# A change to a kernel

A Trainium2 kernel in Tile for eight cores. Each change is traced through the code before it is run; then its result is given, and at the end why.

## The inputs

From the reference program:

~~~python
D_MODEL = 2048
BATCH = 1
SEQ = 1024
DEPTH = 1
CHUNK = 64
EPS = 1e-6
D_A = D_MODEL // 2
A_HEADS = 8
A_DK = D_A // A_HEADS
A_DV = D_A // A_HEADS
D_B = D_MODEL // 2
CONV_W = 3
N_BRANCH = 2
IN_SIZES = (D_A, D_A, D_A, D_A, D_B, D_B, D_B, D_B)
IN_COLS = sum(IN_SIZES)
kernel_name = "hgrn2_shortconv_gated_hybrid"
_drawn_inputs = setup_float32
def setup_float32(seed: int = 0) -> dict:
    key = jax.random.key(0)
    ks = jax.random.split(key, 16)
    f32 = jnp.float32
    nrm = lambda k, shape, scale: (jax.random.normal(k, shape, f32) * scale)
    return {
        "x": nrm(ks[0], (BATCH, SEQ, D_MODEL), 1.0),
        "c": nrm(ks[1], (BATCH, D_MODEL), 1.0),
        "w_ada": nrm(ks[2], (DEPTH, D_MODEL, 3 * D_MODEL), D_MODEL ** -0.5),
        "b_ada": nrm(ks[3], (DEPTH, 3 * D_MODEL), 0.02),
        "g_pre": 1.0 + nrm(ks[4], (DEPTH, D_MODEL), 0.02),
        "w_in": nrm(ks[5], (DEPTH, D_MODEL, IN_COLS), D_MODEL ** -0.5),
        "lb_logits": nrm(ks[6], (DEPTH + 1, D_A), 0.1),
        "g_head_a": 1.0 + nrm(ks[7], (DEPTH, A_DV), 0.02),
        "conv_w": nrm(ks[8], (DEPTH, CONV_W, D_B), CONV_W ** -0.5),
        "conv_b": nrm(ks[9], (DEPTH, D_B), 0.02),
        "w_up_a": nrm(ks[10], (DEPTH, D_A, D_MODEL), D_A ** -0.5),
        "w_up_b": nrm(ks[11], (DEPTH, D_B, D_MODEL), D_B ** -0.5),
        "w_merge": nrm(ks[12], (DEPTH, D_MODEL, N_BRANCH * D_MODEL), D_MODEL ** -0.5),
        "b_merge": nrm(ks[13], (DEPTH, N_BRANCH * D_MODEL), 0.02),
        "w_o": nrm(ks[14], (DEPTH, D_MODEL, D_MODEL), D_MODEL ** -0.5),
        "g_post": 1.0 + nrm(ks[15], (DEPTH, D_MODEL), 0.02),
    }
def setup_float32(seed=0):
    import zlib
    import numpy as np
    out = dict(_drawn_inputs(seed))
    spreads = {}
    factors = {'g_pre': 3.018,
     'lb_logits': 3.998,
     'g_head_a': 64.0,
     'conv_b': 37.842,
     'b_merge': 8.0,
     'g_post': 14.766}
    for name, (base, spread) in spreads.items():
        noise = np.random.default_rng([zlib.crc32(name.encode()), seed]).standard_normal(out[name].shape)
        drawn = base * np.exp(spread * noise) if base else spread * noise
        out[name] = __import__('jax').numpy.asarray(drawn.astype(out[name].dtype))
    for name, factor in factors.items():
        out[name] = (out[name] * factor).astype(out[name].dtype)
    return out
def setup_inputs():
    return {k: jnp.asarray(v).astype(jnp.bfloat16) for k, v in setup_float32(0).items()}
~~~

## The kernel

This version passes the check below.

~~~python
from concourse import mybir
import concourse.bass as bass
from concourse.libnrt import ArmIdentity, get_fabric
from concourse.masks import make_identity
BF = mybir.dt.bfloat16
F32 = mybir.dt.float32
U16 = mybir.dt.uint16
A = mybir.AluOpType
AF = mybir.ActivationFunctionType
G = [list(range(8))]
EPS = 1e-6
D = 2048
KT = 16
def input_shard_spec():
    ax = ("core_a", "core_b", "hbm")
    return {
        "w_up_a": (None, None, ax),
        "w_up_b": (None, None, ax),
        "g_head_a": (None, None),
    }
def kernel(tc, ins, outs):
    nc = tc.nc
    out = outs[0]
    x = ins["x"][0]
    w_ada = ins["w_ada"][0]
    w_in = ins["w_in"][0]
    w_merge = ins["w_merge"][0]
    w_o = ins["w_o"][0]
    pid = nc.sync.partition_id()
    with tc.sbuf_pool(name="sb", bufs=1) as sb, tc.sbuf_pool(name="wk", bufs=1) as wk, \
            tc.psum_pool(name="ps", bufs=1) as pp:
        def slot(i, shape, name, dt=BF):
            return sb.tile(shape, dt, name=name, tag=f"t{i}")
        def big(name, shape=None, dt=F32):
            return pp.tile(shape or [128, 512], dt, name=name, tag="big", bufs=4)
        def tr(name, shape, dt):
            return pp.tile(shape, dt, name=name, tag="tr", bufs=2)
        def sc(name, shape, dt=F32):
            return pp.tile(shape, dt, name=name, tag="sc", bufs=1)
        def ob(name, shape, dt=F32):
            return pp.tile(shape, dt, name=name, tag="ob", bufs=1)
        nosync = mybir.DependencyInfo(mybir.DependencyClass.NoSync, mybir.DependencyReason.DATA)
        sync = mybir.DependencyInfo(mybir.DependencyClass.Sync, mybir.DependencyReason.DATA)
        last = {}
        def keep(key, one):
            if key in last:
                tc.add_manual_dep(one.ins, last[key].ins.name, nosync, reason="issue order")
            last[key] = one
            return one
        def ld(out, in_):
            return keep("ld", nc.sync.dma_start(out=out, in_=in_))
        def ln_exp_tables():
            tc.add_manual_dep(nc.scalar.preload_act_table_set("natural_log_exp_and_others").ins, last["act"].ins.name, nosync,
                              reason="table order")
        def act(*a, **k):
            return keep("act", nc.scalar.activation(*a, **k))
        last["act"] = nc.scalar.preload_act_table_set("natural_log_exp_and_others")
        vec = sb.tile([16, 128], BF, name="vec")
        vecb = sb.tile([16, 128], BF, name="vecb")
        vecc = sb.tile([4, 128], BF, name="vecc")
        xr = [slot(12, [128, D], "xr0"), slot(13, [128, D], "xr1"), slot(14, [128, 512], "xr2"), slot(18, [128, D], "xr3")]
        nc.scalar.dma_start(out=vec[:, :], in_=ins["c"][0].rearrange("(r p) -> r p", p=128))
        for i in range(2):
            ld(xr[i][:], x[128 * i:128 * i + 128, :])
        ld(vecb[:, :], ins["g_pre"][0].rearrange("(r p) -> r p", p=128))
        ada = [slot(j, [128, 4, 512], f"ada{j}") for j in range(4)]
        ada_v = w_ada.rearrange("(k p) e -> p k e", p=128)
        ld(ada[0][:], ada_v[:, 0:4, bass.ds(pid * 512, 512)])
        ld(vecc[:, :], ins["b_ada"][0][bass.ds(pid * 512, 512)].rearrange("(r p) -> r p", p=128))
        for j in range(1, 4):
            ld(ada[j][:], ada_v[:, 4 * j:4 * j + 4, bass.ds(pid * 512, 512)])
        for g in range(4):
            ld(xr[2][32 * g:32 * g + 32, :], x[256:512, 512 * g:512 * g + 512][bass.ds(pid * 32, 32), :])
        wm = [slot(8 + j, [128, 4, 2, 256], f"wm{j}") for j in range(4)]
        wm_v = w_merge.rearrange("(k p) (b e) -> p k b e", p=128, b=2)
        def after(load, event):
            tc.add_manual_dep(load.ins, event.ins.name, sync, reason="the exchange takes the DMA engines first")
            return load
        def load_wm(j, b):
            return ld(wm[j][:, :, b, :], wm_v[:, 4 * j:4 * j + 4, b, bass.ds(pid * 256, 256)])
        for j in range(2):
            load_wm(j, 0)
        ident = sb.tile([128, 128], BF, name="ident")
        make_identity(nc, ident[:])
        ones = sb.tile([128, 128], BF, name="ones")
        nc.gpsimd.memset(ones[:], 1.0)
        onef = wk.tile([128, 128], F32, name="onef", tag="b")
        nc.gpsimd.memset(onef[:], 1.0)
        eps = sb.tile([128, 1], F32, name="eps")
        nc.vector.memset(eps[:], EPS)
        pm = sb.tile([128, 128], F32, name="pm")
        nc.gpsimd.memset(pm[:], 0.0)
        for s in (-96, -64, -32, 0, 32, 64, 96):
            nc.gpsimd.affine_select(out=pm[:], in_=pm[:], compare_op=A.not_equal, fill=1.0, base=s,
                                    pattern=[[-1, 128]], channel_multiplier=1)
        pmb = sb.tile([128, 128], BF, name="pmb")
        nc.gpsimd.tensor_copy(pmb[:], pm[:])
        def dv(one):
            return keep("dve", one)
        vps = sc("vps", [128, 16], BF)
        nc.tensor.transpose(vps[:], vec[:], ident[0:16, 0:16])
        Vc = sb.tile([128, 16], F32, name="Vc")
        dv(nc.vector.tensor_copy(Vc[:], vps[:]))
        ce = sb.tile([128, 16], F32, name="ce")
        act(ce[:], Vc[:], AF.Exp, scale=-1.0)
        cd = sb.tile([128, 16], F32, name="cd")
        dv(nc.vector.tensor_scalar(cd[:], ce[:], 1.0, None, A.add))
        cr = sb.tile([128, 16], F32, name="cr")
        dv(nc.vector.reciprocal(cr[:], cd[:]))
        cs = sb.tile([128, 16, 2], BF, name="cs")
        dv(nc.vector.tensor_tensor(cs[:, :, 0], cr[:], Vc[:], A.mult))
        c2 = sb.tile([128, 16], F32, name="c2")
        dv(nc.vector.tensor_tensor(c2[:], cr[:], Vc[:], A.mult))
        dv(nc.vector.tensor_tensor(cs[:, :, 1], c2[:], cs[:, :, 0], A.subtract))
        xT = [big(f"xT{j}", [128, 4, 256], BF) for j in range(4)]
        for i in range(2):
            for k in range(KT):
                nc.tensor.transpose(xT[k // 4][:, k % 4, 128 * i:128 * i + 128], xr[i][:, 128 * k:128 * k + 128], ident[:])
        dg = wk.tile([128, 4, 128], F32, name="dg", tag="lf")
        rps = sc("rps", [128, 449])
        Rt = wk.tile([128, 448], F32, name="Rt", tag="th")
        xR = sb.tile([128, KT, 256], F32, name="xR", tag="ys1")
        ss = [sb.tile([128, 1], F32, name=f"xss{i}") for i in range(4)]
        COL = [0, 128, 256, 384]
        ROWS = [128, 128, 128, 64]
        junks = [slot((15, 16, 17, 16)[i], [128, 512 if i == 2 else D], f"junk{i}") for i in range(4)]
        def sq(i):
            rows = ROWS[i]
            junk = junks[i]
            if i != 1:
                act(junk[0:rows, :], xr[i][0:rows, :], AF.Square, accum_out=ss[i][0:rows, :])
            else:
                dv(nc.vector.scalar_tensor_tensor(junk[0:rows, :], xr[i][0:rows, :], 1.0, xr[i][0:rows, :],
                                                  A.mult, A.mult, accum_out=ss[i][0:rows, :]))
        def rstd(i):
            rows = ROWS[i]
            ln = sb.tile([128, 1], F32, name=f"xln{i}")
            total = ss[i]
            if i == 2:
                total = rps[:, 448:449]
                pe(nc.tensor.matmul(total, pm[:], ss[2][:], start=True, stop=True, skip_group_check=True))
                fill(3)
            act(ln[0:rows, :], total[0:rows, :], AF.Ln, scale=1.0 / D, bias=eps[0:rows, :])
            rs = sb.tile([128, 1], F32, name=f"xrs{i}")
            act(rs[0:rows, :], ln[0:rows, :], AF.Exp, scale=-0.5)
            dv(nc.vector.tensor_scalar(dg[0:rows, i, 0:rows], ident[0:rows, 0:rows], rs[0:rows, 0:1], None, A.mult))
            mm = nc.tensor.matmul(rps[:, COL[i]:COL[i] + rows], onef[0:rows, :], dg[0:rows, i, 0:rows], start=True, stop=True,
                                  skip_group_check=True)
            if i >= 2:
                pe(mm)
        def pe(one):
            return keep("pe", one)
        xTo = [tr("xToA", [128, 4, 128], BF), tr("xToB", [128, KT, 64], BF)]
        xRo = [sb.tile([128, KT, 32], F32, name="xRoA", tag="ys0"), slot(15, [128, KT, 64], "xRoB", F32)]
        def own_t(i):
            rows = ROWS[2 + i]
            for k in range(4 if i == 0 else KT):
                pe(nc.tensor.transpose(xTo[i][:, k, :], xr[2 + i][0:rows, 128 * k:128 * k + 128], ident[0:rows, 0:rows]))
        def own_r(i):
            lo, rows = COL[2 + i], ROWS[2 + i]
            dv(nc.vector.tensor_copy(Rt[:, lo:lo + rows], rps[:, lo:lo + rows]))
            if i == 0:
                dv(nc.vector.tensor_tensor(xRo[0][:].rearrange("p (g j) t -> p g j t", g=4),
                                           xTo[0][:].rearrange("p j (g t) -> p g j t", g=4),
                                           Rt[:, lo:lo + 128].rearrange("p (g t) -> p g t", g=4).unsqueeze(2)
                                           .to_broadcast([128, 4, 4, 32]), A.mult))
            else:
                dv(nc.vector.tensor_tensor(xRo[1][:], xTo[1][:],
                                           Rt[:, lo:lo + rows].unsqueeze(1).to_broadcast([128, KT, rows]), A.mult))
        sq(0)
        sq(1)
        rstd(0)
        rstd(1)
        dv(nc.vector.tensor_copy(Rt[:, 0:256], rps[:, 0:256]))
        def xr_part(j):
            dv(nc.vector.tensor_tensor(xR[:, 4 * j:4 * j + 4, :], xT[j][:],
                                       Rt[:, 0:256].unsqueeze(1).to_broadcast([128, 4, 256]), A.mult))
        vpb = ob("vpb", [128, 16], BF)
        nc.tensor.transpose(vpb[:], vecb[:], ident[0:16, 0:16])
        V = sb.tile([128, 16], F32, name="V")
        dv(nc.vector.tensor_copy(V[:], vpb[:]))
        for j in range(4):
            xr_part(j)
        mps = ob("mps", [128, 4, 2])
        for k in range(KT):
            for c in range(4):
                one = nc.tensor.matmul(mps[:, c, :], ada[k // 4][:, k % 4, 128 * c:128 * c + 128], cs[:, k, :],
                                 start=(k == 0 and c == 0), stop=False, skip_group_check=True)
            if k == 0:
                for c in range(4):
                    nc.tensor.matmul(mps[:, c, 0:1], vecc[:], ident[0:4, c:c + 1], start=False, stop=False,
                                     skip_group_check=True)
        pe(one)
        msb = sb.tile([128, 4, 2], F32, name="msb")
        keep("act", nc.scalar.copy(msb[:], mps[:]))
        mymod = sb.tile([128, 4], F32, name="mymod")
        mod_made = nc.gpsimd.tensor_tensor(mymod[:], msb[:, :, 0], msb[:, :, 1], A.add)
        mod = sb.tile([128, 8, 4], F32, name="mod")
        with tc.collective(replica_groups=G, shared_outs=[mod[:]], sems=2) as mc:
            recv, sent = mc.sems
            inc = mc.remote_dma_broadcast_einops(mod[:], mymod[:], remote_sem=recv, repeat="R p f -> S p R f", local_sem=sent)
            mc.wait_inc(recv, inc, acquire=[mod[:]])
        after(load_wm(2, 0), mod_made)
        load_wm(3, 0)
        for j in range(4):
            load_wm(j, 1)
        warm = big("warm")
        def fill(n, w=512):
            for _ in range(n):
                pe(nc.tensor.matmul(warm[:, 0:w], ident[:], ada[3][:, 3, 0:w], start=True, stop=True))
        own_t(0)
        sq(2)
        fill(1)
        fill(1, 256)
        rstd(2)
        modf = mod[:].rearrange("p r f -> p (r f)")
        gs = sb.tile([128, 16], F32, name="gs")
        gs1 = sb.tile([128, 16], F32, name="gs1")
        nc.gpsimd.tensor_scalar(gs1[:], modf[:, 16:32], 1.0, None, A.add)
        nc.gpsimd.tensor_tensor(gs[:], gs1[:], V[:], A.mult)
        hT = [sb.tile([128, 8, KT, 32], BF, name=f"hT{q}", tag=f"H{q}") for q in range(4)]
        h0v = hT[0][:].rearrange("p a b c -> p (a b c)").rearrange("p (k t) -> p k t", t=256)
        for k in range(KT):
            if k in (1, 4, 7):
                nc.gpsimd.tensor_scalar(h0v[:, k, :], xR[:, k, :], gs[:, k:k + 1], modf[:, k:k + 1], A.mult, A.add)
            elif k in (0, 3, 5, 9, 11, 14):
                act(h0v[:, k, :], xR[:, k, :], AF.Identity, scale=gs[:, k:k + 1], bias=modf[:, k:k + 1])
            else:
                dv(nc.vector.tensor_scalar(h0v[:, k, :], xR[:, k, :], gs[:, k:k + 1], modf[:, k:k + 1], A.mult, A.add))
            if k == 6:
                own_r(0)
        hown = sb.tile([128, 3, KT, 32], BF, name="hown", tag="xres")
        ht = wk.tile([128, KT, 32], F32, name="ht", tag="bm")
        nc.gpsimd.tensor_tensor(ht[:], xRo[0][:], gs[:].unsqueeze(2).to_broadcast([128, KT, 32]), A.mult)
        h_made = nc.gpsimd.tensor_tensor(hown[:, 0], ht[:], modf[:, 0:16].unsqueeze(2).to_broadcast([128, KT, 32]), A.add)
        mc.wait_inc(sent, nc.gpsimd.remote_dma_broadcast_local_sem_inc, acquire_for_writing=[mymod[:]], block_collective=True)
        def own_rows():
            own_t(1)
            rstd(3)
            own_r(1)
        def own_h():
            for k in range(KT):
                o, i = hown[:, 1:3, k, :], xRo[1][:, k, :].rearrange("p (q t) -> p q t", q=2)
                if k % 2:
                    act(o, i, AF.Identity, scale=gs[:, k:k + 1], bias=modf[:, k:k + 1])
                else:
                    dv(nc.vector.tensor_scalar(o, i, gs[:, k:k + 1], modf[:, k:k + 1], A.mult, A.add))
        def send_h(qs):
            with tc.collective(replica_groups=G, shared_outs=[hT[q][:] for q in qs], sems=1) as cc:
                (recv,) = cc.sems
                inc = 0
                for q in qs:
                    inc += cc.remote_dma_broadcast_einops(hT[q][:], hown[:, q - 1], remote_sem=recv,
                                                          repeat="R p k t -> S p R k t")
                cc.wait_inc(recv, inc, acquire=[hT[q][:] for q in qs])
        send_h((1,))
        def hk(q, k):
            return h0v[:, k, :] if q == 0 else hT[q][:, :, k, :]
        cmask = sb.tile([128, 4, 128], BF, name="cmask")
        nc.gpsimd.memset(cmask[:], 1.0)
        nc.gpsimd.affine_select(out=cmask[:], in_=cmask[:], compare_op=A.is_ge, fill=0.0, base=0,
                                pattern=[[0, 4], [1, 128]], channel_multiplier=-1)
        nc.gpsimd.memset(cmask[0:64, :, 64:128], 0.0)
        smask = sb.tile([128, 512], BF, name="smask")
        nc.gpsimd.memset(smask[:], 1.0)
        nc.gpsimd.memset(smask[:].rearrange("p (c t) -> p c t", t=64)[:, :, 0:1], 0.0)
        at = sb.tile([128, 4, 128], BF, name="at")
        kz = sb.tile([128, 4, 2, 128], BF, name="kz")
        nc.gpsimd.memset(at[:], 0.0)
        nc.gpsimd.memset(kz[:], 0.0)
        u = sb.tile([128, 2 + 1024], BF, name="u")
        nc.gpsimd.memset(u[:, 0:2], 0.0)
        SEG = [1, 2, 5, 6, 0, 3, 4, 7]
        w_in_v = w_in.rearrange("(k p) e -> p k e", p=128)
        win = {}
        def load_win(n):
            s = SEG[n]
            win[s] = slot((n + 4) % 8, [128, KT, 128], f"win{s}")
            return ld(win[s][:], w_in_v[:, :, bass.ds(pid * 128 + s * 1024, 128)])
        for q in range(2):
            one = ld(xr[3][32 * q:32 * q + 32, :], x[256 * (q + 2):256 * (q + 3), :][bass.ds(pid * 32, 32), :])
            if q == 0:
                after(one, h_made)
        load_win(0)
        vec2 = sb.tile([11, 128], BF, name="vec2")
        ld(vec2[0:2, :], ins["lb_logits"][:, bass.ds(pid * 128, 128)])
        ld(vec2[2:3, :], ins["g_head_a"][:, :])
        ld(vec2[3:6, :], ins["conv_w"][0][:, bass.ds(pid * 128, 128)])
        ld(vec2[6:7, :], ins["conv_b"][:, bass.ds(pid * 128, 128)])
        bm_src = ins["b_merge"][0].rearrange("(b c) -> b c", b=2)
        for b in range(2):
            ld(vec2[7 + 2 * b:9 + 2 * b, :], bm_src[b][bass.ds(pid * 256, 256)].rearrange("(r p) -> r p", p=128))
        for n in range(1, 8):
            load_win(n)
        wg = [slot(18 + j, [128, 8, 256], f"wg{j}") for j in range(2)]
        for j in range(2):
            ld(wg[j][:], ada_v[:, 8 * j:8 * j + 8, bass.ds(pid * 256 + 4096, 256)])
        wu = [slot(12, [128, 8, 256], "wua"), slot(13, [128, 8, 256], "wub")]
        for b, nm in enumerate(("w_up_a", "w_up_b")):
            ld(wu[b][:], ins[nm][0].rearrange("(k p) e -> p k e", p=128))
        bg = sb.tile([128, 256], BF, name="bg")
        ld(bg[:], ins["b_ada"][:, bass.ds(pid * 256 + 4096, 256)].to_broadcast([128, 256]))
        gpo = sb.tile([128, 256], BF, name="gpo")
        ld(gpo[:], ins["g_post"][:, bass.ds(pid * 256, 256)].to_broadcast([128, 256]))
        xres = sb.tile([128, 4, 512], BF, name="xres", tag="xres")
        xq = x.rearrange("(q r) c -> r q c", q=4)
        for g in range(4):
            ld(xres[32 * g:32 * g + 32, :, :], xq[bass.ds(pid * 32, 32), :, 512 * g:512 * g + 512])
        wo_slots = [14, 16, 17, 19, 15, 18, 4, 5, 6, 7, 0, 1, 2, 3, 8, 9]
        wo = []
        def load_wo(lo, hi):
            for k in range(lo, hi):
                t = slot(wo_slots[k], [128, D], f"wo{k}")
                ld(t[:], w_o[128 * k:128 * k + 128, :])
                wo.append(t)
        ys = [sb.tile([128, 8, 2, 512], BF, name=f"ys{h}", tag=f"ys{h}") for h in range(2)]
        Sst = [sb.tile([128, 128], F32, name=f"S{i}") for i in range(2)]
        def proj(h, s, name):
            ps = big(f"{name}{h}")
            for qq in range(2):
                for k in range(KT):
                    nc.tensor.matmul(ps[:, 256 * qq:256 * qq + 256], win[s][:, k, :], hk(2 * h + qq, k),
                                     start=(k == 0), stop=(k == KT - 1))
            return ps
        def w5(name, dt=F32, tag=None):
            return wk.tile([128, 512], dt, name=name, tag=tag or name)
        def c3(ap):
            return ap.rearrange("p (c t) -> p c t", t=64)
        def merge(h, hooks={}):
            ps = {(b, c): big(f"mps{b}{c}") for b in range(2) for c in range(2)}
            for qq in range(2):
                for b in range(2):
                    for k in range(KT):
                        for c in range(2):
                            one = nc.tensor.matmul(ps[b, c][:, 256 * qq:256 * qq + 256], wm[k // 4][:, k % 4, b, 128 * c:128 * c + 128],
                                             hk(2 * h + qq, k), start=(k == 0), stop=(k == KT - 1))
                    if (qq, b) in hooks:
                        hooks[qq, b](one)
                    if qq == 1:
                        for c in range(2):
                            t = wk.tile([128, 512], BF, name=f"mg{h}{b}{c}")
                            yield t, ps[b, c], b, c
        mg = {}
        def merge_tanh(h, t, ps, b, c):
            act(t[:], ps[:], AF.Tanh, scale=0.5, bias=bmh[:, 2 * b + c:2 * b + c + 1])
            mg[h, b, c] = t
        def half(h, hook=None):
            fps = proj(h, 1, "f")
            th = w5("th")
            act(th[:], fps[:], AF.Tanh, scale=0.5)
            ln_exp_tables()
            ips = proj(h, 2, "i")
            if hook is not None:
                hook()
            lf = w5("lf")
            act(lf[:], th[:], AF.Ln, scale=h1[:, 0:1], bias=h2[:, 0:1])
            iT = w5("iT", BF)
            nc.scalar.copy(iT[:], ips[:])
            b = w5("b")
            nc.vector.tensor_tensor_scan(b[:], smask[:], lf[:], 0.0, A.mult, A.add)
            kk = w5("kk")
            nc.vector.tensor_scalar(kk[:], th[:], nh1[:, 0:1], h1[:, 0:1], A.mult, A.add)
            bm = w5("bm")
            nc.vector.tensor_tensor(c3(bm[:]), c3(b[:]), c3(b[:])[:, :, 31:32].to_broadcast([128, 8, 64]), A.subtract)
            bl = w5("bl")
            nc.vector.tensor_tensor(c3(bl[:]), c3(b[:])[:, :, 63:64].to_broadcast([128, 8, 64]), c3(b[:]), A.subtract)
            E4 = bl
            act(E4[:], bl[:], AF.Exp)
            E2 = w5("E2", tag="lf")
            act(E2[:], bm[:], AF.Exp, scale=-1.0)
            E1 = bm
            act(E1[:], bm[:], AF.Exp)
            E3 = b
            act(E3[:], b[:], AF.Exp)
            ko = w5("ko", BF)
            nc.vector.tensor_tensor(ko[:], kk[:], E4[:], A.mult)
            kr = w5("kr", BF)
            nc.vector.tensor_tensor(kr[:], kk[:], E2[:], A.mult)
            cps = proj(h, 5, "cc")
            cc_ = w5("cc_", tag="cv")
            nc.scalar.copy(cc_[:], cps[:])
            vt = tr("vt", [128, 4, 128], BF)
            for p in range(4):
                nc.tensor.transpose(vt[:, p, :], iT[:, 128 * p:128 * p + 128], ident[:])
            v = wk.tile([128, 4, 128], BF, name="v")
            nc.vector.tensor_copy(v[:], vt[:])
            vbp = proj(h, 6, "vb")
            o0 = 2 + 512 * h
            nc.vector.tensor_tensor(u[:, o0:o0 + 512], vbp[:], cc_[:], A.mult)
            kt_ = tr("kt_", [128, 4, 128], BF)
            for p in range(4):
                nc.tensor.transpose(kt_[:, p, :], ko[:, 128 * p:128 * p + 128], ident[:])
            nc.vector.tensor_copy(kz[0:64, :, 0, :], kt_[0:64])
            nc.vector.tensor_copy(kz[64:128, :, 1, :], kt_[64:128])
            cv = w5("cv")
            nc.scalar.activation(cv[:], u[:, o0:o0 + 512], AF.Identity, scale=cw[:, 2:3], bias=cw[:, 3:4])
            cv1 = cv
            nc.vector.scalar_tensor_tensor(cv1[:], u[:, o0 - 1:o0 + 511], cw[:, 1:2], cv[:], A.mult, A.add)
            cv2 = cv
            nc.vector.scalar_tensor_tensor(cv2[:], u[:, o0 - 2:o0 + 510], cw[:, 0:1], cv1[:], A.mult, A.add)
            qps = proj(h, 0, "q")
            qr = w5("qr", BF)
            nc.vector.tensor_tensor(qr[:], qps[:], E1[:], A.mult)
            qi = w5("qi", BF)
            nc.vector.tensor_tensor(qi[:], qps[:], E3[:], A.mult)
            Sb = wk.tile([128, 8, 128], BF, name="Sb")
            if h == 0:
                nc.vector.memset(Sst[0][:], 0.0)
            for g2 in range(2):
                ds = tr(f"ds{g2}", [128, 4, 128], F32)
                for c in range(4):
                    p = 2 * g2 + c // 2
                    nc.tensor.matmul(ds[:, c, :], kz[:, p, c % 2, :], v[:, p, :], start=True, stop=True)
                for c in range(4):
                    n = 4 * g2 + c
                    cur, nxt = Sst[n % 2], Sst[(n + 1) % 2]
                    if not (h == 0 and n == 0):
                        nc.scalar.copy(Sb[:, n, :], cur[:])
                    nc.vector.scalar_tensor_tensor(nxt[:], cur[:], E3[:, 64 * n + 63:64 * n + 64], ds[:, c, :], A.mult, A.add)
            zps = proj(h, 3, "z")
            tz = w5("tz")
            act(tz[:], zps[:], AF.Tanh, scale=0.5)
            zs = tz
            nc.vector.scalar_tensor_tensor(zs[:], tz[:], 1.0, zps[:], A.add, A.mult)
            scp = sc("scp", [128, 4, 128])
            for p in range(4):
                nc.tensor.matmul(scp[:, p, :], kr[:, 128 * p:128 * p + 128], qr[:, 128 * p:128 * p + 128], start=True, stop=True)
            nc.vector.copy_predicated(at[:], cmask[:].bitcast(U16), scp[:])
            bps = proj(h, 4, "bb")
            cb = cv2
            nc.vector.tensor_tensor(cb[:], bps[:], cv2[:], A.mult)
            op = ob("op", [128, 512])
            for p in range(4):
                first = h == 0 and p == 0
                nc.tensor.matmul(op[:, 128 * p:128 * p + 128], v[:, p, :], at[:, p, :], start=True, stop=False,
                                 skip_group_check=True)
                for e in range(2):
                    n = 2 * p + e
                    if first and e == 0:
                        continue
                    nc.tensor.matmul(op[:, 64 * n:64 * n + 64], Sb[:, n, :], qi[:, 64 * n:64 * n + 64], start=False,
                                     stop=True, skip_group_check=True)
            o2 = w5("o2", BF, tag="iT")
            nc.scalar.activation(o2[:], op[:], AF.Square)
            zbp = proj(h, 7, "zb")
            y = wk.tile([128, 2, 512], BF, name="y")
            tzb = w5("tzb")
            act(tzb[:], zbp[:], AF.Tanh, scale=0.5)
            ssp = sc("ssp", [128, 512])
            nc.tensor.matmul(ssp[:], ones[:], o2[:], start=True, stop=True)
            ln_exp_tables()
            ln = w5("rs")
            act(ln[:], ssp[:], AF.Ln, scale=1.0 / 128, bias=eps[:, 0:1])
            zbs = tzb
            nc.vector.scalar_tensor_tensor(zbs[:], tzb[:], 1.0, zbp[:], A.add, A.mult)
            rs = ln
            act(rs[:], ln[:], AF.Exp, scale=-0.5)
            nc.vector.tensor_tensor(y[:, 1, :], cb[:], zbs[:], A.mult)
            on = rs
            nc.vector.scalar_tensor_tensor(on[:], op[:], gh[:, 0:1], rs[:], A.mult, A.mult)
            nc.vector.tensor_tensor(y[:, 0, :], on[:], zs[:], A.mult)
            with tc.collective(replica_groups=G, shared_outs=[ys[h][:]], sems=1) as cc:
                (recv,) = cc.sems
                inc = cc.remote_dma_broadcast_einops(ys[h][:], y[:], remote_sem=recv, repeat="R p b t -> S p R b t")
                cc.wait_inc(recv, inc, acquire=[ys[h][:]])
        V2 = sb.tile([128, 11], F32, name="V2")
        bmh = sb.tile([128, 4], F32, name="bmh")
        def channel_vectors(mm):
            last["pe"] = mm
            vps2 = ob("vps2", [128, 11], BF)
            pe(nc.tensor.transpose(vps2[:], vec2[:], ident[0:11, 0:11]))
            dv(nc.vector.tensor_copy(V2[:], vps2[:]))
            dv(nc.vector.tensor_scalar(bmh[:], V2[:, 7:11], 0.5, None, A.mult))
            own_rows()
        for i, one in enumerate(merge(0, {(0, 1): lambda mm: sq(3), (1, 0): channel_vectors})):
            merge_tanh(0, *one)
            if i == 1:
                own_h()
                send_h((2, 3))
        lbd = sb.tile([128, 1], F32, name="lbd")
        dv(nc.vector.tensor_tensor(lbd[:], V2[:, 0:1], V2[:, 1:2], A.subtract))
        lbt = sb.tile([128, 1], F32, name="lbt")
        act(lbt[:], lbd[:], AF.Tanh, scale=0.5)
        h1 = sb.tile([128, 1], F32, name="h1")
        dv(nc.vector.tensor_scalar(h1[:], lbt[:], -0.25, 0.25, A.mult, A.add))
        nh1 = sb.tile([128, 1], F32, name="nh1")
        dv(nc.vector.tensor_scalar(nh1[:], lbt[:], 0.25, -0.25, A.mult, A.add))
        h2 = sb.tile([128, 1], F32, name="h2")
        dv(nc.vector.tensor_scalar(h2[:], lbt[:], 0.25, 0.75, A.mult, A.add))
        gh = sb.tile([128, 1], F32, name="gh")
        dv(nc.vector.tensor_scalar(gh[:], V2[:, 2:3], 0.5, None, A.mult))
        cw = sb.tile([128, 4], F32, name="cw")
        dv(nc.vector.tensor_scalar(cw[:], V2[:, 3:7], 0.5, None, A.mult))
        half(0)
        csb = wk.tile([128, KT, 32], BF, name="csb", tag="qr")
        nc.vector.tensor_copy(csb[:], cs[:, :, 0:1].to_broadcast([128, KT, 32]))
        gps = big("gps", [128, 256])
        for k in range(KT):
            g = k % 4
            nc.tensor.matmul(gps[32 * g:32 * g + 32, :], csb[:, k, :], wg[k // 8][:, k % 8, :], start=(k < 4), stop=(k >= 12),
                             tile_position=(0, 32 * g))
        ghi = wk.tile([128, 256], BF, name="ghi", tag="kk")
        nc.scalar.copy(ghi[:], gps[:])
        glo = wk.tile([128, 256], BF, name="glo", tag="qi")
        nc.vector.tensor_tensor(glo[:], gps[:], ghi[:], A.subtract)
        gp = sb.tile([128, 512], BF, name="gp")
        def gate2():
            gpt = big("gpt", [128, 256])
            nc.tensor.matmul(gpt[:], pmb[:], ghi[:], start=True, stop=False)
            nc.tensor.matmul(gpt[:], pmb[:], glo[:], start=False, stop=True)
            ga = wk.tile([128, 256], F32, name="ga", tag="tz")
            nc.vector.tensor_tensor(ga[:], gpt[:], bg[:], A.add)
            gb = wk.tile([128, 256], BF, name="gb", tag="tzb")
            nc.vector.scalar_tensor_tensor(gb[:], ga[:], 0.5, gpo[:], A.mult, A.mult)
            gall = slot(18, [128, 8, 256], "gall")
            with tc.collective(replica_groups=G, shared_outs=[gall[:]], sems=1) as cc:
                (recv,) = cc.sems
                inc = cc.remote_dma_broadcast_einops(gall[:], gb[:], remote_sem=recv, repeat="R p f -> S p R f")
                cc.wait_inc(recv, inc, acquire=[gall[:]])
            gallf = gall[:].rearrange("p r f -> p (r f)")
            for g in range(4):
                nc.vector.tensor_copy(gp[32 * g:32 * g + 32, :], gallf[32 * g:32 * g + 32, 512 * g:512 * g + 512])
        load_wo(0, 5)
        half(1, gate2)
        load_wo(5, 14)
        for one in merge(1):
            merge_tanh(1, *one)
        load_wo(14, 16)
        rr = [sb.tile([128, 8, 2, 32], BF, name=f"rr{q}") for q in range(4)]
        for h in range(2):
            for qq in range(2):
                q = 2 * h + qq
                mt = wk.tile([128, 8, 2, 32], BF, name="mt", tag=("qr", "qi", "y", "Sb")[q])
                for c in range(2):
                    part = []
                    for b in range(2):
                        ps = big("ups", [128, 256])
                        for k in range(8):
                            nc.tensor.matmul(ps[:], wu[b][:, k, 128 * c:128 * c + 128], ys[h][:, k, b, 256 * qq:256 * qq + 256],
                                             start=(k == 0), stop=(k == 7))
                        t = wk.tile([128, 256], F32, name=f"pp{b}", tag=("kk", "bl")[b])
                        nc.vector.scalar_tensor_tensor(t[:], mg[h, b, c][:, 256 * qq:256 * qq + 256], 1.0, ps[:], A.add, A.mult)
                        part.append(t)
                    nc.vector.tensor_tensor(mt[:, :, c, :], part[0][:].rearrange("p (s t) -> p s t", t=32),
                                            part[1][:].rearrange("p (s t) -> p s t", t=32), A.add)
                with tc.collective(replica_groups=G, shared_outs=[rr[q][:]], sems=1) as cc:
                    (recv,) = cc.sems
                    inc = cc.remote_dma_broadcast_einops(rr[q][:], mt[:], remote_sem=recv, rearrange="R p S c t -> S p R c t")
                    cc.wait_inc(recv, inc, acquire=[rr[q][:]])
        ln_exp_tables()
        place = {ArmIdentity(k, n=128).logical: ArmIdentity(k, n=128).pa for k in range(128)}
        fabric = get_fabric()
        def to_first():
            for arm in tc.SwitchCoreId([mybir.EngineType.Pool, mybir.EngineType.SP], n=128):
                rank = arm.logical % 8
                first = place[arm.logical - rank]
                def mask(pa_):
                    return fabric.get_dma_mask(pa_.rid, int(pa_.se_id), first.rid, int(first.se_id))
                def engines(pa_):
                    return bin(mask(pa_)).count("1")
                if rank == 0:
                    cc.wait_entry_barrier(synchronizes=[])
                for i, (rv, q, lo, n) in enumerate(pieces):
                    if rank != 0:
                        cc.remote_dma(rv[:, rank, :], rv[:, 0, :], remote_sem=cc.sems[i], pid=first.pnc,
                                      routing_id=first.rid, dma_engine_mask=mask(arm.pa),
                                      local_sem=cc.sems[5] if i == 3 else None)
                    else:
                        cc.wait_inc(cc.sems[i], sum(engines(place[arm.logical + r]) for r in range(1, 8)),
                                    acquire=[rv[:, 1:8, :]])
                        for g in range(4):
                            cols = slice(512 * g + lo, 512 * g + lo + n)
                            nc.sync.dma_start(out=out[0, 256 * q:256 * q + 256, cols].rearrange("(r t) c -> t r c", t=32),
                                              in_=rv[32 * g:32 * g + 32, :, :])
                if rank != 0:
                    cc.wait_inc(cc.sems[5], engines(arm.pa), acquire_for_writing=[pieces[3][0][:, 0, :]], block_collective=True)
        def wproj(q, ps, lo, hi, c0, n):
            for k in range(lo, hi):
                for g in range(4):
                    one = nc.tensor.matmul(ps[32 * g:32 * g + 32, :], rr[q][:, k // 2, k % 2, :],
                                           wo[k][:, 512 * g + c0:512 * g + c0 + n],
                                           start=(k == 0), stop=(k == KT - 1), tile_position=(0, 32 * g))
                    if k == lo and g == 0:
                        keep("w", one)
            last["w"] = one
            return one
        def fv(one):
            return keep("fin", one)
        def gather(q, pg, ps, c0):
            n = ps.shape[-1]
            jk = wk.tile([128, n], BF, name="jk", tag="iT")
            ss = wk.tile([128, 1], F32, name="oss", tag=f"oss{c0}")
            act(jk[:], ps[:], AF.Square, accum_out=ss[:])
            fv(nc.vector.tensor_tensor(pg[:, c0:c0 + n], ps[:], gp[:, c0:c0 + n], A.mult))
            return ss
        def total(parts):
            tot = sc("tot", [128, 1])
            for i, ss in enumerate(parts):
                keep("w", nc.tensor.matmul(tot[:], pm[:], ss[:], start=(i == 0), stop=(i == len(parts) - 1)))
            return tot
        def finish(q, pg, tot):
            ln = wk.tile([128, 1], F32, name="oln")
            act(ln[:], tot[:], AF.Ln, scale=0.25 / D, bias=eps[:, 0:1])
            rs = wk.tile([128, 1], F32, name="ors")
            act(rs[:], ln[:], AF.Exp, scale=-0.5)
            for rv, of, lo, n in pieces:
                if of == q:
                    fv(nc.vector.scalar_tensor_tensor(rv[:, 0, :], pg[:, lo:lo + n], rs[:, 0:1], xres[:, q, lo:lo + n],
                                                      A.mult, A.add))
        rvs = [sb.tile([128, 8, 512 if i < 3 else 256], BF, name=f"rv{i}", tag=("H0", "H1", "H2", "H3", "ys0")[i])
               for i in range(5)]
        pieces = [(rvs[q], q, 0, 512) for q in range(3)] + [(rvs[3], 3, 0, 256), (rvs[4], 3, 256, 256)]
        with tc.collective(replica_groups=G, shared_outs=[rv[:] for rv in rvs], sems=6) as cc:
            held = None
            for q in range(4):
                pg = w5("pg", tag=("th", "lf")[q % 2])
                parts = []
                n = 512 if q < 3 else 256
                cut = 4 * 512 // n
                for c0 in range(0, 512, n):
                    ps = big("wps", [128, n])
                    if held is not None and c0 == 0:
                        wproj(q, ps, 0, cut, c0, n)
                        tot = total(held[2])
                        wproj(q, ps, cut, KT, c0, n)
                        finish(*held[:2], tot)
                    else:
                        wproj(q, ps, 0, KT, c0, n)
                    parts.append(gather(q, pg, ps, c0))
                held = (q, pg, parts)
            finish(*held[:2], total(parts))
            to_first()
~~~

## The check

Each version is built for the chip and then run in the instruction-level simulator with its race detector on. The run must end, and the outputs must be finite and agree with the reference within bounds. A version can fail by a data race, a semaphore race, a deadlock, NaN or inf, wrong values, a read of memory that it has not written, or a refusal by the build. The simulator fills memory that was never written with NaN and refuses most reads of bytes that still belong to an earlier tile. Tile gives a tile its slot at its first write; tiles of one tag take their slots in the order in which the code first writes them, while other ready work may be reordered; a deadlock over slots is found when the kernel is built. The race detector takes semaphore waits and drains, with what follows from them, as order. Queue order serves between TensorE's matmuls and transposes, except in the row-tile case below; on another engine it does not order a compute instruction's write after an earlier compute instruction's read, whatever the distance. It also counts as data races, when nothing orders them, two engines on one PSUM bank and 32-partition quadrant, reads included; two matmuls from different row tiles of one tiling mode into one bank and quadrant; and two Pool instructions in which different Q7 cores both read or both write the same 16 partitions, the cores being counted from each operand's start partition. A wait on an engine's compute instruction covers its earlier compute instructions. Most reads of SBUF or PSUM bytes last written under another tensor's name are refused, padding included.

## Change 1, to the kernel above

~~~diff
--- before.py
+++ after.py
@@ -550,8 +550,14 @@
         ln_exp_tables()
         place = {ArmIdentity(k, n=128).logical: ArmIdentity(k, n=128).pa for k in range(128)}
         fabric = get_fabric()
+        def twin(i):
+            return pieces[i][3] < 512 and pieces[i][2] == 0
+        def write(rv, q, lo, n, g, r0, r1):
+            rows = out[0, 256 * q + 32 * r0:256 * q + 32 * r1, 512 * g + lo:512 * g + lo + n]
+            eng = nc.scalar if q == 3 and g % 2 else nc.sync
+            eng.dma_start(out=rows.rearrange("(r t) c -> t r c", t=32), in_=rv[32 * g:32 * g + 32, r0:r1, :])
         def to_first():
-            for arm in tc.SwitchCoreId([mybir.EngineType.Pool, mybir.EngineType.SP], n=128):
+            for arm in tc.SwitchCoreId([mybir.EngineType.Pool, mybir.EngineType.SP, mybir.EngineType.Activation], n=128):
                 rank = arm.logical % 8
                 first = place[arm.logical - rank]
                 def mask(pa_):
@@ -560,20 +566,23 @@
                     return bin(mask(pa_)).count("1")
                 if rank == 0:
                     cc.wait_entry_barrier(synchronizes=[])
-                for i, (rv, q, lo, n) in enumerate(pieces):
-                    if rank != 0:
+                if rank != 0:
+                    for i, (rv, q, lo, n) in enumerate(pieces):
                         cc.remote_dma(rv[:, rank, :], rv[:, 0, :], remote_sem=cc.sems[i], pid=first.pnc,
                                       routing_id=first.rid, dma_engine_mask=mask(arm.pa),
-                                      local_sem=cc.sems[5] if i == 3 else None)
-                    else:
-                        cc.wait_inc(cc.sems[i], sum(engines(place[arm.logical + r]) for r in range(1, 8)),
-                                    acquire=[rv[:, 1:8, :]])
-                        for g in range(4):
-                            cols = slice(512 * g + lo, 512 * g + lo + n)
-                            nc.sync.dma_start(out=out[0, 256 * q:256 * q + 256, cols].rearrange("(r t) c -> t r c", t=32),
-                                              in_=rv[32 * g:32 * g + 32, :, :])
-                if rank != 0:
-                    cc.wait_inc(cc.sems[5], engines(arm.pa), acquire_for_writing=[pieces[3][0][:, 0, :]], block_collective=True)
+                                      local_sem=cc.sems[6] if twin(i) else None)
+                    firsts = [p[0][:, 0, :] for i, p in enumerate(pieces) if twin(i)]
+                    cc.wait_inc(cc.sems[6], len(firsts) * engines(arm.pa), acquire_for_writing=firsts, block_collective=True)
+                    continue
+                for i, (rv, q, lo, n) in enumerate(pieces):
+                    if (q, lo) == (3, 0):
+                        for p in pieces[i:]:
+                            for g in range(4):
+                                write(*p, g, 0, 1)
+                    cc.wait_inc(cc.sems[i], sum(engines(place[arm.logical + r]) for r in range(1, 8)),
+                                acquire=[rv[:, 1:8, :]])
+                    for g in range(4):
+                        write(rv, q, lo, n, g, int(q == 3), 8)
         def wproj(q, ps, lo, hi, c0, n):
             for k in range(lo, hi):
                 for g in range(4):
@@ -607,10 +616,11 @@
                 if of == q:
                     fv(nc.vector.scalar_tensor_tensor(rv[:, 0, :], pg[:, lo:lo + n], rs[:, 0:1], xres[:, q, lo:lo + n],
                                                       A.mult, A.add))
-        rvs = [sb.tile([128, 8, 512 if i < 3 else 256], BF, name=f"rv{i}", tag=("H0", "H1", "H2", "H3", "ys0")[i])
-               for i in range(5)]
-        pieces = [(rvs[q], q, 0, 512) for q in range(3)] + [(rvs[3], 3, 0, 256), (rvs[4], 3, 256, 256)]
-        with tc.collective(replica_groups=G, shared_outs=[rv[:] for rv in rvs], sems=6) as cc:
+        rvs = [sb.tile([128, 8, 512 if i < 2 else 256], BF, name=f"rv{i}", tag=("H0", "H1", "H2", "H3", "ys0", "ys1")[i])
+               for i in range(6)]
+        pieces = [(rvs[0], 0, 0, 512), (rvs[1], 1, 0, 512)]
+        pieces += [(rvs[2 + i], 2 + i // 2, 256 * (i % 2), 256) for i in range(4)]
+        with tc.collective(replica_groups=G, shared_outs=[rv[:] for rv in rvs], sems=7) as cc:
             held = None
             for q in range(4):
                 pg = w5("pg", tag=("th", "lf")[q % 2])
~~~

### Trace

1. The hunks in order.
   - New `twin(i)`: true for a 256-wide piece with `lo == 0`. New `write(...)`: one output DMA of column group `g`, ranks `r0:r1`, on `nc.scalar` for `q == 3` and odd `g`, else on `nc.sync`.
   - `SwitchCoreId` gains the Activation engine.
   - Sender arms: all sends, with `local_sem=cc.sems[6]` on twins, then one wait on `sems[6]`, then `continue`.
   - Rank 0 arm: before the wait for piece (3, 0), rank 0's own rows of the q = 3 pieces are written; ranks 1 to 7 follow after each wait.
   - `rvs` becomes six tiles (tags H0, H1, H2, H3, ys0, ys1), `pieces` six entries, `sems=7`.

2. Pieces by hand. `pieces[0] = (rv0, 0, 0, 512)`, `[1] = (rv1, 1, 0, 512)`. For i = 0..3: `(rv2, 2, 0, 256)`, `(rv3, 2, 256, 256)`, `(rv4, 3, 0, 256)`, `(rv5, 3, 256, 256)`. Twins are indices 2 and 4. Semaphores 0 to 5 are receive counts, 6 is the local one: seven, matching `sems=7`. No index collides.

3. Slots. H tags hold `[128, 8, 16, 32]` BF, 8192 bytes per partition. rv0 and rv1 take 8·512·2 = 8192, the 256-wide tiles 4096. Tag ys0 held xRoA (2048) and ys[0] (8·2·512·2 = 16384); ys1 held xR (16·256·4 = 16384) and ys[1] (16384). rv5 fits in ys1. No tag grows, so no space question arises.

4. Does rv5 in ys1 deadlock or get its slot too early? Its first local write is in `finish(3, ...)`, after the loop. ys[1] is read by `merge`-stage up-projections for h = 1, whose products go through `mt` and the rr exchange into every `wproj`. The `qq = 0` reads precede the q = 2 work by data, and the `qq = 1` reads the q = 3 work. Order of first writes per tag: ys1 has xR, ys1, rv5, each written in code order. No cycle appears.

5. Remote writes into rank 0's rv5 while rank 0 still reads ys[1]: is that closed? `shared_outs=[rv[:] for rv in rvs]` lists all six tiles, so the collective's entry covers them, and rank 0 calls `cc.wait_entry_barrier(synchronizes=[])` as before. A peer's send of a piece can start only after the collective's ready signals, which depend on release of the shared_outs' slots. In the old code rv4 in ys0 relied on the same declaration; rv5 is in the list in the same form. rv5's slot must be free on rank 0 when it signals ready. ys[1] is last read by the h = 1 up-projections, and every core's rr[2] and rr[3] sends come after those reads. rank 0's readiness therefore does not depend on pieces of this collective. Closed.

6. Does the tile shape match what is written? `finish` loops over pieces with `of == q`. For q = 2 it now writes `rv2[:, 0, :]` from `pg[:, 0:256]` and `rv3[:, 0, :]` from `pg[:, 256:512]`, both with `xres[:, 2, lo:lo+n]`. For q = 0 and 1, n = 512. For q = 3, rv4 and rv5. `gather` still works on 512 columns for q < 3, and both halves lie in the same pg. Shapes agree.

7. Sender's local wait. Each twin's `remote_dma` adds `engines(arm.pa)` to `sems[6]`. Two twins give 2·engines, and the wait is `len(firsts) * engines(arm.pa)`, so only the full count passes. No increment is left over and no intermediate threshold is used. The Trainium skill on DMA warns that two DMAs sharing one semaphore can satisfy a threshold meant for one of them; here the threshold is the total, so that warning does not bite.

8. Only twins name a local semaphore in the call: pieces 0, 1, 3 and 5 pass `local_sem=None`, as in the passing code pieces 0, 1, 2 and 4 did. Do their sources get rewritten by this kernel? After `to_first` nothing writes any rv on a sender. The acquired list `firsts` is two APs, rv2 and rv4, each of which was a source. The call takes a list, and the passing call gave a list of one.

9. Three engines in the switch. The body issues Pool (remote DMAs), SP and now Activation DMAs. `nc.scalar.dma_start` is an HWDGE issue, legal by the Trainium skill on DMA. Waits: `cc.wait_inc(..., acquire=[rv[:, 1:8, :]])` must order a read on the Activation queue too. Tile tracks the acquire as a write of that AP and derives waits for each later reader, whichever engine; the passing code had its reader on SP while the collective's instructions are on Pool. Activation's instructions are inside the arm, and Activation is in the switch's list, so that engine branches as well.

10. Are Activation's earlier instructions, such as the `finish(3)` Exp, inside the switch? No, they precede it. Is there a cycle where Activation's branch waits on something later? The last `act` feeds `fv`, which feeds rv4 and rv5, which the arm reads. Order is forward only.

11. Rank 0's early write. For i = 4 (`(q, lo) == (3, 0)`), `pieces[4:]` gives rv4 and rv5, g = 0..3, r0 = 0, r1 = 1. Rows are `out[0, 768:800, 512g+lo : +256]`, rearranged `(r t) c -> t r c` with t = 32, giving `[32, 1, 256]`; source `rv[32g:32g+32, 0:1, :]` is `[32, 1, 256]`. Source bytes come from `finish(3)` under the names rv4 and rv5, so they are written. Remote arrivals hit `rv[:, 1:8, :]`, disjoint columns.

12. Remaining rows. For q = 3, `write(..., int(True) = 1, 8)`: rows 800 to 1024, 7 ranks, source `rv[.., 1:8, :]`. For q < 3, r0 = 0: 256 rows. Piece 2 covers columns 512g..+256 and piece 3 512g+256..+512. Together all 1024 rows and 2048 columns are covered once, so no two DMAs write one byte of `out`.

13. Receive counts: each piece is sent by ranks 1 to 7 once, each adding engines of its mask; the wait sums over r = 1..7 for semaphore i. Six sends, six waits, on distinct semaphores. The rank 0 order of waits is 0 to 5, and each sender issues in index order, so nothing waits on a later send.

14. `continue` in the arm loop: `SwitchCoreId` is a generator driven by `for`; `continue` resumes it just as falling off the end does. Arms with rank 0 skip `sems[6]`, as they skipped `sems[5]` before; every semaphore index still appears in some arm. The blocking call `block_collective=True` remains in sender arms only, as before.

15. Weighing. Slots, counts, shapes and coverage all close. The riskiest access is the Activation queue's read of rv4 and rv5 at odd g: its local part is ordered by the tracked write in `finish`, the remote part by `acquire=[rv[:, 1:8, :]]` with Activation named in the switch. The second risk, rv5 over ys[1], closes with `shared_outs`. The forecast is that it passes.

Verdict before the run: it passes the check (chance of passing: 82 in 100).

### Result

The version passed the check.

## Why change 1 passed

A near version failed with a semaphore race:

~~~text
concourse.bass_interp.WorkerRaceCondition: Worker process crashed during simulation: 4 (exit code 1), 6 (exit code 1)
Worker 4 raised bass_rust.SemaphoreRace: Pool (I-2332) waits for semaphore $102 collective_1_88 >= 48, which can be met by Pool (I-2327) (incremented it to 48) and also by Pool (I-2329) (incremented it to 64): on hardware the wait may pass after either.
(The other workers' errors are in this exception's `raised`, and on stderr.)
~~~

From that version to this one:

~~~diff
--- before.py
+++ after.py
@@ -572,15 +572,12 @@
                                       routing_id=first.rid, dma_engine_mask=mask(arm.pa),
                                       local_sem=cc.sems[6] if twin(i) else None)
-                    for i in range(len(pieces)):
-                        if twin(i):
-                            cc.wait_inc(cc.sems[6], engines(arm.pa), acquire_for_writing=[pieces[i][0][:, 0, :]],
-                                        block_collective=True)
+                    firsts = [p[0][:, 0, :] for i, p in enumerate(pieces) if twin(i)]
+                    cc.wait_inc(cc.sems[6], len(firsts) * engines(arm.pa), acquire_for_writing=firsts, block_collective=True)
                     continue
                 for i, (rv, q, lo, n) in enumerate(pieces):
-                    r0 = int(q == 3)
-                    if r0:
-                        for g in range(4):
-                            write(rv, q, lo, n, g, 0, 1)
-                for i, (rv, q, lo, n) in enumerate(pieces):
+                    if (q, lo) == (3, 0):
+                        for p in pieces[i:]:
+                            for g in range(4):
+                                write(*p, g, 0, 1)
                     cc.wait_inc(cc.sems[i], sum(engines(place[arm.logical + r]) for r in range(1, 8)),
                                 acquire=[rv[:, 1:8, :]])
~~~

The easiest place to break is the sender's local semaphore. Two sends, the twins at indices 2 and 4, both increment `cc.sems[6]`. The near version waited for them one at a time, each with `engines(arm.pa)` and `block_collective=True`, after all the sends had been issued. Its message shows a Pool wait for `$102` at `>= 48`, which the increment to 48 and also the one to 64 can meet. A partial count shared by two unordered sends does not say which has finished. That is the detector's rule in the message, and the Trainium skill on DMA gives the same hazard for two transfers in flight on one semaphore.

Here `cc.wait_inc(cc.sems[6], len(firsts) * engines(arm.pa), acquire_for_writing=firsts, block_collective=True)` makes one wait for the sum of both sends, so no wait rests on part of it.

On rank 0 each piece has its own receive semaphore. `acquire=[rv[:, 1:8, :]]` holds the later DMAs that read those ranks, on SP or Activation, until the count arrives. The early writes read only `rv[:, 0, :]`, which `finish` makes, and the later `r0 = 1` leaves those rows out. `rv5` over `ys1` is named in `shared_outs`, and rank 0 keeps `wait_entry_barrier`.

On a chip. No chip run of this version is shown, and a pass in the simulator leaves that open.

The trace in hindsight. The forecast was right. Step 7 decided it: one wait at the full total of the two twins.





Step 4 is false where it says that the products of the h = 1 up-projections go "into every `wproj`": they go into `rr[2]` and `rr[3]`, which only `wproj` for q = 2 and q = 3 reads. Step 5 is false where it puts the `rr[2]` sends after all the reads of `ys[1]`: `rr[2]` is made from the `qq = 0` columns alone and is sent in the code before the `qq = 1` reads, so only `rr[3]` follows those. Neither slip changes the forecast.

Step 5 rested on a guess about how ready signals follow slot release, partly on likeness to the passing code. Step 9's tracking of `acquire` across engines and step 14's view of `continue` as harmless were also unproved there. The pass settles these for the simulator only.

To carry over. When two sends in flight add to one local semaphore and neither's increments are ordered after the other's, check that the wait asks for their combined total and not for a share that either send, or the next, can meet.
